# A change to a kernel

A Trainium2 kernel in raw Bass. Each change is traced through the code before it is run; then its result is given, and at the end why.

## The inputs

From the reference program:

~~~python
D_MODEL = 1024
BATCH = 1
SEQ = 512
DEPTH = 1
SB_HEADS = 8
SB_HEAD_DIM = 64
SB_WIDTH = SB_HEADS * SB_HEAD_DIM
SB_BLOCK = 128
GDN_HEADS = 4
GDN_HEAD_DIM = 128
GDN_WIDTH = GDN_HEADS * GDN_HEAD_DIM
GDN_CONV = 4
GDN_CHUNK = 64
D_MIX = SB_WIDTH + GDN_WIDTH
D_IN = 3 * SB_WIDTH + 4 * GDN_WIDTH + 2 * GDN_HEADS
PEER_HEADS = 8
PEER_NKEYS = 128
PEER_EXPERTS = PEER_NKEYS * PEER_NKEYS
PEER_DKEY = 256
PEER_HALF = PEER_DKEY // 2
PEER_TOPK = 16
PEER_TOKEN_BLOCK = 128
EPS = 1e-6
kernel_name = 'hybrid_stickbreak_gdn_peer'
_drawn_inputs = setup_inputs
def setup_inputs(seed: int = 0) -> dict:
    key = jax.random.key(seed)
    ks = jax.random.split(key, 17)
    f32 = jnp.float32
    L = DEPTH
    def nrm(k, shape, scale):
        return jax.random.normal(k, shape, f32) * scale
    def gain(k, shape):
        return 1.0 + 0.02 * jax.random.normal(k, shape, f32)
    dt = jnp.exp(jax.random.uniform(ks[8], (L, GDN_HEADS), f32, math.log(1e-3), math.log(1e-1)))
    return {
        'x': jax.random.normal(ks[0], (BATCH, SEQ, D_MODEL), f32),
        'norm1_g': gain(ks[1], (L, D_MODEL)),
        'w_in': nrm(ks[2], (L, D_MODEL, D_IN), D_MODEL ** -0.5),
        'sb_q_norm_g': gain(ks[3], (L, SB_HEAD_DIM)),
        'sb_k_norm_g': gain(ks[4], (L, SB_HEAD_DIM)),
        'sb_out_norm_g': gain(ks[5], (L, SB_HEAD_DIM)),
        'gdn_conv_w': nrm(ks[6], (L, GDN_CONV, 3 * GDN_WIDTH), GDN_CONV ** -0.5),
        'gdn_a_log': jnp.log(jax.random.uniform(ks[7], (L, GDN_HEADS), f32, 1.0, 16.0)),
        'gdn_dt_bias': dt + jnp.log(-jnp.expm1(-dt)),
        'gdn_out_norm_g': gain(ks[9], (L, GDN_HEAD_DIM)),
        'w_out': nrm(ks[10], (L, D_MIX, D_MODEL), D_MIX ** -0.5),
        'norm2_g': gain(ks[11], (L, D_MODEL)),
        'peer_w_q': nrm(ks[12], (L, D_MODEL, PEER_HEADS * PEER_DKEY), D_MODEL ** -0.5),
        'peer_keys1': nrm(ks[13], (L, PEER_HEADS, PEER_NKEYS, PEER_HALF), PEER_HALF ** -0.5),
        'peer_keys2': nrm(ks[14], (L, PEER_HEADS, PEER_NKEYS, PEER_HALF), PEER_HALF ** -0.5),
        'peer_u': nrm(ks[15], (L, PEER_EXPERTS, D_MODEL), D_MODEL ** -0.5),
        'peer_v': nrm(ks[16], (L, PEER_EXPERTS, D_MODEL), PEER_TOPK ** -0.5),
    }
def setup_inputs(seed=0):
    import zlib
    import numpy as np
    out = dict(_drawn_inputs(seed))
    spreads = {}
    factors = {'sb_q_norm_g': 5.552,
     'sb_k_norm_g': 6.448,
     'sb_out_norm_g': 3.399,
     'gdn_out_norm_g': 15.256,
     'norm2_g': 13.034}
    for name, (base, spread) in spreads.items():
        noise = np.random.default_rng([zlib.crc32(name.encode()), seed]).standard_normal(out[name].shape)
        drawn = base * np.exp(spread * noise) if base else spread * noise
        out[name] = __import__('jax').numpy.asarray(drawn.astype(out[name].dtype))
    for name, factor in factors.items():
        out[name] = (out[name] * factor).astype(out[name].dtype)
    return out
~~~

## The kernel

This version passes the check below. Parts that the changes do not touch are left out, as marked.

~~~python
import math
from contextlib import ExitStack
import concourse.bass as bass
from concourse import mybir
ALU = mybir.AluOpType
ACT = mybir.ActivationFunctionType
AX = mybir.AxisListType
F32 = mybir.dt.float32
I32 = mybir.dt.int32
U32 = mybir.dt.uint32
P = 128
D = 1024
T = 512
NT = T // P
DC = D // P
SBH, SBD = 8, 64
SBW = SBH * SBD
GH, GD = 4, 128
GW = GH * GD
CONV = 4
EPS = 1e-6
COL_GQ, COL_Z = 3 * SBW, 3 * SBW + 3 * GW
COL_AB = COL_Z + GW
PH, NKEYS, HALF, TOPK = 8, 128, 128, 16
NS = 2 * PH
SEL = PH * TOPK
# ... lines 27 to 30 left out
GT = 2
NG = NT // GT
TG = GT * P
BLOCK_COL = {"gq": COL_GQ, "gk": COL_GQ + GW, "gv": COL_GQ + 2 * GW, "z": COL_Z,
             "sq": 0, "sk": SBW, "sv": 2 * SBW}
CHANNELS = ("gq", "gk", "gv")
BLOCKS = [["gk", "gq", "gv", "z", "sk", "sq", "sv"], ["sk", "sq", "sv", "gk", "gq", "gv", "z"]]
WCOLS = 256
NBLK = 2 * len(BLOCKS[0])
NUNIT = 2 * NBLK
WRING = [3, 2]
AT_ONCE = [4, 2, 1, 1]
# ... lines 43 to 45 left out
UH = 2
UK = UH * TOPK
NQ = P // UK
UNITS = NT * PH // UH
# ... lines 50 to 56 stand in the diff
        out.append(m)
        want = len(extra) * (i + 1) // len(main)
        out += extra[j:want]
        j = want
    return out
# ... lines 62 to 68 left out
def recur(t):
    return [("nw", t, 0), ("vn", t, 0), ("os", t, 0), ("on", t, 0)]
def stick(tiles):
    steps = [(t, i) for t in tiles for i in range(SBH // AT_ONCE[t])]
    out = []
    for k in range(len(steps) + 2):
        if k < len(steps):
            out.append(("z",) + steps[k])
        if 1 <= k <= len(steps):
            out.append(("r",) + steps[k - 1])
        if k >= 2:
            out.append(("o",) + steps[k - 2])
    return out
def route(t):
    return [("h2T", t, 0), ("h2T", t, 1), ("q", t, 0), ("q", t, 1), ("s", t, 0), ("q", t, 2), ("s", t, 1),
            ("q", t, 3), ("s", t, 2), ("s", t, 3)]
def first_group():
    after = {0: [("ga", 0, 0)], 1: [("silu", 0, 0), ("ga", 0, 1)], 4: [("silu", 0, 3), ("ss", 0, 0)],
             5: [("silu", 0, 4), ("ga", 0, 2)], 8: [("silu", 0, 7), ("ss", 0, 1)],
             10: [("silu", 0, 9), ("qk", 0, 0), ("qk", 1, 0)], 13: [("mv", 0, 0)], 14: [("mv", 1, 0), ("mk", 0, 0)],
             15: [("mk", 1, 0)], 18: [("sn", 0, 1)], 19: [("sn", 1, 1)], 20: [("sback", 0, 1)],
             21: [("sback", 1, 1)], 22: [("sn", 0, 0)], 23: [("sn", 1, 0)], 24: [("sback", 0, 0)], 25: [("sback", 1, 0)]}
    head, late = [], []
    for u in range(NUNIT):
        at = head if u <= 5 else late
        at.append(("proj", 0, u))
        at += after[u] if u in after else [("silu", 0, u - 1)] if 1 <= u <= 12 else []
    chains = []
# ... lines 97 to 106 stand in the diff
             6: ("sn", 2, 0), 7: ("sn", 3, 0), 8: ("sback", 2, 0), 9: ("sback", 3, 0)}
    for u in range(12):
        out.append(("proj", 1, u))
        if u in norms:
            out.append(norms[u])
    out += stick([2, 3]) + [("osn", 2, 0), ("osn", 3, 0), ("ga", 1, 0)]
    for u in range(12, NUNIT):
        out.append(("proj", 1, u))
# ... lines 115 to 141 stand in the diff
    return at
def banks_of(step, turn):
    kind, t, i = step
    a, b = [(4, 5), (6, 7), (0, 1), (0, 1)][t]
    if kind in ("bc", "os") or kind == "y" and 1 <= i < NL - 1:
        return [a, b]
    if kind in ("kk", "x", "mk", "nw"):
        return [a]
    if kind in ("qk", "y", "mv", "vn"):
        return [b]
    if kind == "z":
# ... lines 153 to 170 stand in the diff
    BEFORE, AT = first_group(), places()
    ORDER = BEFORE + [step for n in sorted(AT) for step in AT[n]]
    USE, filled_so_far, turn = {}, [0] * 8, 0
    for step in ORDER:
        got = banks_of(step, turn)
        for slot, b in enumerate(got):
# ... lines 177 to 183 left out
    with ExitStack() as ctx:
# ... lines 185 to 188 left out
        arena = sb("arena", [P, 203 * KB])
        def at(kb, *shape):
            n = math.prod(shape)
            o = int(kb * KB)
            v = arena[:, o:o + n]
            if len(shape) == 2:
                v = v.rearrange("p (a b) -> p a b", a=shape[0])
            elif len(shape) == 3:
                v = v.rearrange("p (a b c) -> p a b c", a=shape[0], b=shape[1])
            return v
        xs = at(0, NT, D)
        S = at(189, GH, P)
# ... lines 201 to 205 left out
        wab = at(187.5, DC, 2 * GH)
# ... lines 207 to 211 left out
        wbuf = [[at(24 + 8 * i, DC, WCOLS) for i in range(3)], [at(146 + 8 * i, DC, WCOLS) for i in range(2)]]
# ... lines 213 to 218 left out
        ztok = [at(170, GT, GW), at(174, GT, GW)]
        stage = {"sk": [at(142.25, GT, SBW), at(174, GT, SBW)], "sq": [at(146.25, GT, SBW), at(178, GT, SBW)]}
# ... lines 221 to 229 stand in the diff
            return [at(k, GH, P) for k in (i0, i1, i2, i2)]
# ... lines 231 to 241 stand in the diff
        UB, VB = 8, 8
        v_row = [at(16 + 4 * i, D) for i in range(VB)]
        u_row = [at(48 + 4 * i, D) for i in range(UB)]
        zrows = [at(80, UK * ZG), at(84.5, UK * ZG)]
        eid = [at(89 + 0.5 * i, SEL).bitcast(U32) for i in range(2)]
        gates = [at(90 + 0.5 * i, SEL) for i in range(2)]
# ... lines 248 to 257 left out
        g2b = at(106, D)
        qs = [at(110, NS, P), at(122, NS, P)]
        h2T = at(118, DC, P)
        iota = sb("iota", [P, TOPK])
        ident = sb("ident", [P, P])
# ... lines 263 to 272 left out
        st = sb("st", [P, 4, 32])
# ... lines 274 to 277 left out
        psum = ctx.enter_context(nc.psum_tensor("psum", [P, 8, 512], F32))
        bank = [psum[:, i] for i in range(8)]
# ... lines 280 to 282 left out
        w_block_in = [[sem(f"w{g}{i}_in") for i in range(WRING[g])] for g in range(NG)]
        x_in = [sem(f"x{t}_in") for t in range(NT)]
        res_in = [sem(f"res{t}_in") for t in range(NT)]
        bank_full = [sem(f"bank{b}_full") for b in range(8)]
        bank_read = [sem(f"bank{b}_read") for b in range(8)]
# ... lines 288 to 294 left out
        def filled(kind, t, i=0, slot=0):
            b, n = USE[kind, t, i, slot]
            return bank_full[b], n
        def read(kind, t, i=0, slot=0):
            b, n = USE[kind, t, i, slot]
            return bank_read[b], n
        def bank_for(kind, t, i=0, slot=0):
# ... lines 302 to 309 left out
        block = ctx.enter_context(nc.Block())
# ... lines 311 to 321 stand in the diff
                w_block(0, b)
            for b in range(WRING[0], NBLK):
                w_block(0, b)
                if b == WRING[0]:
                    sp.wait_ge(*filled("ht", 0, DC - 1))
# ... lines 327 to 350 stand in the diff
            for b in range(NBLK):
                w_block(1, b)
# ... lines 353 to 369 stand in the diff
                for q in range(NQ):
                    sp.dma_start(out_d[q * UK:(q + 1) * UK, i], xs[q::NQ, i]).then_inc(s["stored"], 16)
            sp.wait_ge(s["stored"], 16 * NQ * NT)
        @block.gpsimd
        def _(pool):
# ... lines 375 to 379 left out
            tri(ident[:], ones[:], ALU.is_equal, 0, 1, -1, 0.0).then_inc(s["ident_rdy"], 1)
# ... lines 381 to 411 left out
            def gather_u(i, c):
                n = i * SEL + c
                if c % TOPK == 0:
                    pool.wait_ge(s["eid_rdy"], i * PH + c // TOPK + 1)
# ... lines 416 to 429 left out
            pool.wait_ge(*filled("wo", 1, 1))
            for n in range(NT * SEL + UK):
                k, j = divmod(n, UK)
# ... lines 433 to 440 stand in the diff
                    pool.wait_ge(*filled("q", 1, 3))
# ... lines 442 to 444 left out
        def _(pe):
# ... lines 446 to 450 left out
            def project(g, u):
                name, part, k = unit(g, u)
                slot, b = u // 2 % WRING[g], u // 2
                ps = claim("proj", g, u)
                if k == 0:
                    pe.wait_ge(w_block_in[g][slot], 16 * (b // WRING[g] + 1))
# ... lines 457 to 464 left out
                mm.then_inc(filled("proj", g, u)[0], 1)
            def gate_steps(g, i):
                if i == 0:
                    ps = claim("ga", g, 0)
                    pe.wait_ge(s["wab_in"], 16)
# ... lines 470 to 608 left out
            def step_(kind, t, i):
# ... lines 610 to 619 left out
                elif kind == "ss":
# ... lines 621 to 626 left out
                    mm.then_inc(filled("ss", t, i)[0], 1)
                elif kind == "sback":
# ... lines 629 to 633 left out
                    mm.then_inc(filled("sback", t, i)[0], 1)
                elif kind in ("z", "r", "o"):
                    attention(kind, t, i)
                elif kind == "mix":
# ... lines 638 to 640 left out
                    else:
                        pe.wait_ge(s["on_rdy"], t + 1)
# ... lines 643 to 645 left out
                    mm.then_inc(filled("mix", t, i)[0], 1)
                elif kind == "wo":
                    ps = claim("wo", t, i)
                    for a in range(2):
                        pe.wait_ge(*read("mix", t, a))
                    if i == 0:
                        pe.wait_ge(s["wout_in"], 16 * DC * (t // GT + 1))
                    for c in range(DC):
                        mm = pe.matmul(ps, mixT[t][:, c], w_out_s[t // GT][c][:, i * 512:(i + 1) * 512], start=c == 0, stop=c == DC - 1)
                    mm.then_inc(filled("wo", t, i)[0], 1)
                elif kind == "h2T":
# ... lines 657 to 663 stand in the diff
                    if i == 0:
                        pe.wait_ge(s["wq_in"], 16 * DC * (t // GT + 1))
                        for a in range(2):
                            pe.wait_ge(*read("h2T", t, a))
# ... lines 668 to 672 left out
                elif kind == "s":
                    ps = claim("s", t, i)
                    pe.wait_ge(*read("q", t, i))
                    pe.wait_ge(s["keys_in"], 16 * (t // GT + 1))
# ... lines 677 to 683 stand in the diff
                if j == 0:
                    if k % (SEL // UK) == 0:
# ... lines 686 to 690 left out
                        for half in range(2):
                            pe.wait_ge(*read("wo", i, half))
# ... lines 693 to 711 left out
            for n in range(NT * SEL + UK):
                for step in AT.get(n, []):
                    step_(*step)
                k, j = divmod(n, UK)
                if k >= 1 and j % NQ == NQ - 1:
                    rows(k - 1, j - NQ + 1)
# ... lines 718 to 724 stand in the diff
                    (ggc[:], gdn_out_norm_g[0].rearrange("(p o) -> p o", o=1))]
            for i, g in enumerate((sb_q_norm_g, sb_k_norm_g, sb_out_norm_g)):
                for half in range(2):
                    pars.append((sgc[half * SBD:(half + 1) * SBD, i:i + 1], g[0].rearrange("(p o) -> p o", o=1)))
            for dst, src in pars:
                act.dma_start(dst, src).then_inc(s["par_in"], 16)
            act.wait_ge(s["g1_in"], 16)
            def gate_steps(g, i):
# ... lines 733 to 738 stand in the diff
                    act.activation(gt2[:, tiles], gt2[:, tiles], ACT.Exp)
                    act.activation(gt3[:, tiles], ab[:, tiles, GH:], ACT.Exp, scale=-1.0)
                    act.drain()
# ... lines 742 to 747 stand in the diff
                    act.activation(ekd[:, tiles], sums[:, 1], ACT.Exp)
# ... lines 749 to 751 left out
            def projected(g, u):
                name, part, k = unit(g, u)
                ps = bank_for("proj", g, u)[:, 0:TG]
                act.wait_ge(*filled("proj", g, u))
                if name in CHANNELS:
# ... lines 757 to 759 left out
                    ins = act.copy(raw[g][n % 2][:, CONV - 1:], ps)
                elif name == "z":
                    ins = act.activation(ztok[g][:, k, part * WCOLS:(part + 1) * WCOLS], ps, ACT.Silu)
                else:
                    dst = sv[g] if name == "sv" else stage[name][g]
                    ins = act.copy(dst[:, k, part * WCOLS:(part + 1) * WCOLS], ps)
                ins.then_inc(read("proj", g, u)[0], 1)
            def silu(g, u):
                name, part, k = unit(g, u)
                n = UNITS_DONE.index(("proj", g, u))
                act.wait_ge(s["conv_done"], n + 1)
                dst = {"gk": gkT, "gq": gqT, "gv": gvT}[name][g][:, 2 * part + k]
                act.activation(dst, conv[g][n % 2], ACT.Silu).then_inc(s["silu_done"], 1)
            def attention(kind, t, i):
                n, g = STICKS.index((t, i)), t // GT
# ... lines 775 to 780 stand in the diff
                    act.activation(e, bank_for("z", t, i)[:, 0:width], ACT.Abs)
# ... lines 782 to 785 left out
                elif kind == "r":
# ... lines 787 to 789 left out
                    act.activation(wts[g][n % 2][:, 0:width], bank_for("z", t, i)[:, 0:width], ACT.Exp).then_inc(read("z", t, i)[0], 1)
# ... lines 791 to 795 left out
            def step_(kind, t, i):
# ... lines 797 to 809 left out
                elif kind == "ss":
                    act.drain()
                    if i:
                        act.wait_ge(*filled("ss", t, 0))
# ... lines 814 to 820 left out
                elif kind == "sback":
                    act.wait_ge(*filled("sback", t, i))
                    act.activation((skT if i else sqT)[g][:, :, t % GT * P:(t % GT + 1) * P], heads(bank_for("sback", t, i)), ACT.Copy,
                                   scale=sgc[:, i:i + 1]).then_inc(read("sback", t, i)[0], 1)
                elif kind in ("z", "r", "o"):
                    attention(kind, t, i)
                elif kind == "bc":
# ... lines 828 to 832 left out
                    for h in range(GH):
                        ins = act.activation(decT[t][:, h], decT[t][:, h], ACT.Exp, bias=ngc[:, t, h:h + 1])
                    ins.then_inc(s["dec_rdy"], 1)
                elif kind == "mk":
# ... lines 837 to 839 left out
                    for h in range(GH):
                        act.activation(kd[t][:, h], ps[:, h], ACT.Copy, scale=ekd[:, t, h:h + 1])
                        ins = act.activation(kbe[t][:, h], ps[:, h], ACT.Copy, scale=nbe[:, t, h:h + 1])
                    ins.then_inc(read("mk", t)[0], 1)
                elif kind == "mv":
                    act.wait_ge(s["gate_dve"], 3 * g + 2)
                    act.wait_ge(*filled("mv", t))
                    for h in range(GH):
                        ins = act.activation(vb[t][:, h], heads(bank_for("mv", t))[:, h], ACT.Copy, scale=beta[:, t, h:h + 1])
# ... lines 849 to 852 left out
                elif kind == "os":
# ... lines 854 to 857 left out
                    act.copy(og[g][:, t % GT], bank_for("os", t)).then_inc(read("os", t)[0], 1)
                elif kind == "osn":
# ... lines 860 to 862 left out
                    act.activation(osb_sq[t], osb[g][:, t % GT], ACT.Square).then_inc(s["osq_rdy"], 1)
                elif kind == "mix":
                    act.wait_ge(*filled("mix", t, i))
                    if t == 3 and i == 0:
                        act.wait_ge(*filled("wo", 2, 1))
                    gain = ggc[:] if i else sgc[:, 2:3]
                    act.activation(mixT[t][:, 4 * i:4 * i + 4], heads(bank_for("mix", t, i)), ACT.Copy, scale=gain
                                   ).then_inc(read("mix", t, i)[0], 1)
                elif kind == "h2T":
                    act.wait_ge(*filled("h2T", t, i))
                    if t and i == 0:
                        act.wait_ge(*filled("q", t - 1, 3))
                    act.copy(h2T[:, 4 * i:4 * i + 4], heads(bank_for("h2T", t, i))).then_inc(read("h2T", t, i)[0], 1)
                elif kind == "q":
                    act.wait_ge(*filled("q", t, i))
                    if t >= 2:
                        act.wait_ge(s["picked"], (t - 1) * PH)
                    act.copy(qs[t % 2][:, 4 * i:4 * i + 4], heads(bank_for("q", t, i))).then_inc(read("q", t, i)[0], 1)
                elif kind == "s":
                    act.wait_ge(*filled("s", t, i))
                    act.copy(qs[t % 2][:, 4 * i:4 * i + 4], heads(bank_for("s", t, i))).then_inc(read("s", t, i)[0], 1)
# ... lines 884 to 889 left out
            def finish(i):
                act.wait_ge(s["v_free"], SEL * (i + 1))
                for half in range(2):
                    ins = act.copy(xs[:, i, half * 512:(half + 1) * 512], bank[6 + half])
                ins.then_inc(s["y_out"], 1)
            def load_h2(i):
                act.wait_ge(s["h2_rdy"], i + 1)
                if i:
                    act.wait_ge(s["u_free"], i * SEL)
                else:
# ... lines 900 to 906 stand in the diff
                act.wait_ge(s["dots_rdy"], k + 1)
                act.activation(gel[:, c], dots[:, c], ACT.Gelu).then_inc(s["gel_rdy"], 1)
            for step in BEFORE:
                step_(*step)
            for n in range(NT * SEL + 1):
                i, c = divmod(n, SEL)
                if i and c == 0 and i < NT:
# ... lines 914 to 919 stand in the diff
                    soft(SOFT[n])
                for step in AT.get(n, []):
                    step_(*step)
            finish(NT - 1)
        @block.vector
        def _(dve):
# ... lines 926 to 941 left out
            def scale_x(g):
# ... lines 943 to 950 left out
                dve.tensor_scalar(xn[g][:, 1], xn[g][:, 1], sc[:, 1:2], None, ALU.mult).then_inc(s["xn_rdy"], 1)
            def conv_unit(g, u):
                name, part, k = unit(g, u)
# ... lines 954 to 959 left out
                dve.wait_ge(*read("proj", g, u))
# ... lines 961 to 967 left out
                for j in range(1, CONV):
                    dve.drain()
                    ins = dve.scalar_tensor_tensor(c, r[:, j:j + TG], w[:, j:j + 1], c, ALU.mult, ALU.add)
# ... lines 971 to 1008 left out
                dve.tensor_copy(st[:, 3, 0:n], bank_for("ss", g, i)[:, 0:n]).then_inc(read("ss", g, i)[0], 1)
# ... lines 1010 to 1018 left out
            def norm_heads(v, sq, extra):
                ss, rs = st[:, 3, 0:SBH], st[:, 0, 0:SBH]
# ... lines 1021 to 1037 left out
            def delta(kind, t, i):
# ... lines 1039 to 1046 left out
                    dve.tensor_tensor(decT[t], heads(bank_for("bc", t)), causal_add[:].unsqueeze(1).to_broadcast([P, GH, P]), ALU.add
                                      ).then_inc(read("bc", t)[0], 1)
                    dve.wait_ge(s["silu_done"], 12 * g + 4)
                    dve.wait_ge(*filled("bc", t, 0, 1))
                    dve.tensor_tensor(kbT[t], gkT[g][:, :, tile_], heads(bank_for("bc", t, 0, 1)), ALU.mult
                                      ).then_inc(read("bc", t, 0, 1)[0], 1)
# ... lines 1053 to 1055 left out
                    dve.tensor_tensor(AT_[t], heads(bank_for("kk", t)), decT[t], ALU.mult).then_inc(read("kk", t)[0], 1)
                elif kind == "qk":
# ... lines 1058 to 1060 left out
                    dve.tensor_tensor(attnT[t], heads(bank_for("qk", t)), decT[t], ALU.mult).then_inc(read("qk", t)[0], 1)
# ... lines 1062 to 1077 left out
                elif kind == "os":
                    dve.wait_ge(*filled("os", t, 0, 1))
# ... lines 1080 to 1082 left out
                    dve.tensor_tensor(S, S, heads(bank_for("os", t, 0, 1)), ALU.add).then_inc(read("os", t, 0, 1)[0], 1)
                    dve.drain()
                    dve.engine_nop().then_inc(s["s_rdy"], 1)
                elif kind == "on":
                    ss, rs = st[:, 3, 0:GH], st[:, 0, 0:GH]
                    dve.wait_ge(*read("os", t))
                    dve.wait_ge(s["rs_rdy"], 2 * g + 2)
                    for u in range(unit_of(g, "z", 0, 0), unit_of(g, "z", 1, 1) + 1):
                        dve.wait_ge(*read("proj", g, u))
# ... lines 1092 to 1099 left out
                    for h in range(GH):
                        c = slice(h * GD, (h + 1) * GD)
                        ins = dve.scalar_tensor_tensor(og[g][:, t % GT, c], og[g][:, t % GT, c], rs[:, h:h + 1], ztok[g][:, t % GT, c],
                                                       ALU.mult, ALU.mult)
# ... lines 1104 to 1119 stand in the diff
                    scale_x(t)
                elif kind == "proj" and unit(t, i)[0] in CHANNELS:
# ... lines 1122 to 1131 left out
                elif kind == "osn":
                    dve.wait_ge(s["osq_rdy"], t + 1)
                    norm_heads(osb[g][:, t % GT], osb_sq[t], 1.0).then_inc(s["osn_rdy"], 1)
                elif kind == "wo":
                    dve.wait_ge(*filled("wo", t, i))
                    dve.wait_ge(res_in[t], 16)
                    xv = xs[:, t, i * 512:(i + 1) * 512]
# ... lines 1139 to 1144 stand in the diff
            def top16(out, idx, vals, left):
                for o, i_, v, l_ in zip(out, idx, vals, left):
# ... lines 1147 to 1153 left out
                    dve.max(o[:, 8:16], l_)
                dve.drain()
# ... lines 1156 to 1170 stand in the diff
                top16([best], [pos], [cand], [crest])
                dve.drain()
# ... lines 1173 to 1178 stand in the diff
                for e, q in ((eq1, pos1), (eq2, pos2)):
                    dve.tensor_tensor(e, q.unsqueeze(2).to_broadcast([P, TOPK, TOPK]), idb16, ALU.is_equal)
                dve.drain()
                for e, a in ((eq1, 0), (eq2, 1)):
                    dve.tensor_tensor(e, e, topi[:, a].unsqueeze(1).to_broadcast([P, TOPK, TOPK]), ALU.mult)
                dve.drain()
                dve.tensor_reduce(id1, eq1, AX.X, ALU.add)
                dve.tensor_reduce(id2, eq2, AX.X, ALU.add)
                dve.drain()
                dve.scalar_tensor_tensor(into_id[:, c], id1, float(NKEYS), id2, ALU.mult, ALU.add).then_inc(s["eid_rdy"], 1)
                if h % UH == UH - 1:
                    k = (t * PH + h) // UH
                    if k >= 2 * PH // UH:
# ... lines 1192 to 1197 stand in the diff
                dve.wait_ge(s["e_out"], k + 1)
                dve.tensor_reduce(esum[:, 0:UH], v, AX.X, ALU.add)
                dve.drain()
                dve.reciprocal(erec[:, 0:UH], esum[:, 0:UH])
# ... lines 1202 to 1213 left out
                dve.tensor_tensor(zrows[k % 2].rearrange("p (g x) -> p g x", x=ZG)[:, :, 0:NQ].rearrange("p (a b) x -> p a b x", a=NQ),
                                  wT.rearrange("p (a b) -> p a b", a=NQ).unsqueeze(3).to_broadcast([P, NQ, UK // NQ, NQ]),
                                  quarter.unsqueeze(1).unsqueeze(1).to_broadcast([P, NQ, UK // NQ, NQ]),
                                  ALU.mult).then_inc(s["z_rdy"], 1)
# ... lines 1218 to 1224 stand in the diff
                if i and c == 0:
                    dve.wait_ge(s["h2p_rdy"], i + 1)
                dve.wait_ge(u_in[n % UB], 16 * (n // UB + 1))
                dve.tensor_tensor_reduce(u_row[n % UB], u_row[n % UB], h2p, 1.0, 0.0, ALU.mult, ALU.add,
                                         dots[:, c:c + 1]).then_inc(s["u_free"], 1)
                if c % UK == UK - 1:
                    dve.drain()
# ... lines 1232 to 1239 stand in the diff
_OUTS = ((1, T, D), "float32")
def kernel(**inputs):
    import numpy as _np
    import concourse.bacc as _bacc
# ... lines 1244 to 1256 stand in the diff
        args.append(nc.dram_tensor(f"in_{name}", v.shape, _mybir.dt.from_np(v.dtype), kind="ExternalInput").ap())
    out = nc.dram_tensor("out_0", _OUTS[0], _mybir.dt.from_np(_np.dtype(_OUTS[1])), kind="ExternalOutput").ap()
    layer_kernel(nc, *args, out)
    r = _run(nc, [arrays], core_ids=[0])
    return r.results[0]["out_0"]
~~~

## The check

Each version is built for the chip and then run in the instruction-level simulator with its race detector on. The run must end, and the outputs must be finite and agree with the reference within bounds. A version can fail by a data race, a semaphore race, a deadlock, NaN or inf, wrong values, a read of memory that it has not written, or a refusal by the build. The simulator fills memory that was never written with NaN and refuses most reads of bytes that still belong to an earlier tile. The race detector takes semaphore waits and drains, with what follows from them, as order. Queue order serves between TensorE's matmuls and transposes, except in the row-tile case below; on another engine it does not order a compute instruction's write after an earlier compute instruction's read, whatever the distance. It also counts as data races, when nothing orders them, two engines on one PSUM bank and 32-partition quadrant, reads included; two matmuls from different row tiles of one tiling mode into one bank and quadrant; and two Pool instructions in which different Q7 cores both read or both write the same 16 partitions, the cores being counted from each operand's start partition. A wait on an engine's compute instruction covers its earlier compute instructions. Most reads of SBUF or PSUM bytes last written under another tensor's name are refused, padding included.

## Change 1, to the kernel above

~~~diff
--- before.py
+++ after.py
@@ -50,7 +50,9 @@
 ZG, ZW = 36, 32
 CHOOSE_AT, CHOOSE_EVERY = SEL - 15, 14
 CHOSEN = {max((i - 1) * SEL + CHOOSE_AT + CHOOSE_EVERY * h, h): (i, h) for i in range(NT) for h in range(PH)}
-SOFT = {n + 1: (i * PH + h) // UH for n, (i, h) in CHOSEN.items() if h % UH == UH - 1}
+PARTS = 3
+PART_AT = {n + part: (i, h, part) for n, (i, h) in CHOSEN.items() for part in range(PARTS)}
+SOFT = {n + 2: (i * PH + h) // UH for n, (i, h) in CHOSEN.items() if h % UH == UH - 1}
 def spread(main, extra):
     out, j = [], 0
     for i, m in enumerate(main):
@@ -97,10 +99,14 @@
     for a, b in zip(inverse(0), inverse(1)):
         chains += [a, b]
     out = [("ht", 0, i) for i in range(DC)] + head + spread(late, chains)
-    out += spread(stick([0, 1]), recur(0) + recur(1))
-    out += [("osn", 0, 0), ("mix", 0, 0), ("mix", 0, 1), ("osn", 1, 0), ("wo", 0, 0), ("wo", 0, 1), ("n2", 0, 0)]
-    out += [("mix", 1, 0), ("mix", 1, 1), ("wo", 1, 0)] + route(0)[:2] + [("wo", 1, 1), ("n2", 1, 0)]
-    return out + route(0)[2:] + route(1)
+    out += [("z", 0, 0), ("z", 0, 1), ("nw", 0, 0), ("r", 0, 0), ("vn", 0, 0), ("r", 0, 1), ("o", 0, 0), ("os", 0, 0),
+            ("o", 0, 1), ("on", 0, 0), ("osn", 0, 0), ("z", 1, 0), ("z", 1, 1), ("nw", 1, 0), ("mix", 0, 1),
+            ("r", 1, 0), ("vn", 1, 0), ("mix", 0, 0), ("r", 1, 1), ("o", 1, 0), ("wo", 0, 0), ("z", 1, 2), ("o", 1, 1),
+            ("wo", 0, 1), ("n2", 0, 0), ("z", 1, 3), ("r", 1, 2), ("os", 1, 0), ("r", 1, 3), ("o", 1, 2), ("o", 1, 3)]
+    out += route(0)[:2] + [("on", 1, 0), ("osn", 1, 0), ("q", 0, 0), ("mix", 1, 1), ("mix", 1, 0), ("s", 0, 0), ("wo", 1, 0),
+                           ("choose", 0, 0), ("wo", 1, 1), ("n2", 1, 0), ("q", 0, 1), ("s", 0, 1), ("q", 0, 2), ("s", 0, 2),
+                           ("q", 0, 3), ("s", 0, 3)]
+    return out + route(1)
 def second_group():
     out = [("ht", 1, i) for i in range(DC)]
     norms = {2: ("sn", 2, 1), 3: ("sn", 3, 1), 4: ("sback", 2, 1), 5: ("sback", 3, 1),
@@ -115,27 +121,27 @@
         if 13 <= u <= 24:
             out.append(("silu", 1, u - 1))
         out += {13: [("ga", 1, 1)], 16: [("ss", 1, 0)], 17: [("ga", 1, 2)], 20: [("ss", 1, 1)]}.get(u, [])
+    mixed = [[("mix", t, 0), ("mix", t, 1), ("wo", t, 0), ("wo", t, 1)] for t in (2, 3)]
     for t in (2, 3):
         steps = inverse(t)
-        out += steps[:2] + [("qk", t, 0)] + steps[2:8] + [("mv", t, 0)] + steps[8:12] + [("mk", t, 0)] + steps[12:]
+        out += steps[:2] + [("qk", t, 0), ("mv", t, 0), ("mk", t, 0)] + steps[2:10]
+        out += steps[10:] if t == 2 else spread(steps[10:], mixed[0])
         out += recur(t)
-    out += [("mix", 2, 0), ("mix", 2, 1), ("wo", 2, 0), ("wo", 2, 1)]
-    out += [("mix", 3, 0), ("mix", 3, 1), ("wo", 3, 0), ("wo", 3, 1)]
+    out += mixed[1]
     cost = {"ht": 0.4, "proj": 1.5, "silu": 0.0, "ga": 0.5, "ss": 0.7, "sn": 0.9, "sback": 0.6, "o": 0.5, "bc": 1.2,
             "kk": 0.8, "qk": 0.8, "mk": 0.6, "mv": 0.6, "nw": 0.8, "os": 1.2, "on": 1.2, "mix": 0.6, "wo": 2.2}
     return [(step, cost.get(step[0], 1.0)) for step in out]
-BEGIN, END = 27, 205
+BEGIN, END = 25, 207
 def places():
     at = {}
     steps = second_group()
-    free = [n for n in range(BEGIN, END) if n not in CHOSEN]
     total, done = sum(c for _, c in steps), 0.0
     for step, c in steps:
-        at.setdefault(free[int(done / total * len(free))], []).append(step)
+        at.setdefault(BEGIN + int(done / total * (END - BEGIN)), []).append(step)
         done += c
     at.setdefault(END + 1, []).append(("n2", 2, 0))
     for j, step in enumerate(route(2)):
-        at.setdefault(END + 7 + 2 * j, []).append(step)
+        at.setdefault(END + 9 + 3 * j, []).append(step)
     at.setdefault(2 * SEL + 64, []).append(("n2", 3, 0))
     for j, step in enumerate(route(3)):
         at.setdefault(2 * SEL + 86 + 2 * j, []).append(step)
@@ -153,18 +159,19 @@
         return [i % 2 + (0 if t < GT else 2)]
     if kind == "o":
         return [i % 2 + (2 if t < GT else 0)]
-    if kind in ("h2T", "q", "s") or kind in ("mix", "wo") and t < GT:
+    if kind in ("mix", "wo") and t < GT:
+        return [(a, b)[i]]
+    if kind in ("h2T", "q", "s"):
         return [turn % 4]
     if kind in ("mix", "wo") or kind == "sback" and t >= GT:
         return [2 + turn % 2]
     if kind in ("ht", "proj", "ss", "sback") or kind == "ga" and i != 1:
         return [turn % 4 if t == 0 or kind == "sback" else 2 + turn % 2]
     return []
-def layer_kernel(nc, x, norm1_g, w_in, sb_q_norm_g, sb_k_norm_g, sb_out_norm_g, gdn_conv_w, gdn_a_log,
+def layer_kernel(nc, x, norm1_g, w_in, w_ab, sb_q_norm_g, sb_k_norm_g, sb_out_norm_g, gdn_conv_w, gdn_a_log,
                  gdn_dt_bias, gdn_out_norm_g, w_out, norm2_g, peer_w_q, keys_t, peer_u, peer_v, out):
     x_d = x[0].rearrange("(t p) d -> p t d", p=P)
     out_d = out[0].rearrange("(t p) d -> p t d", p=P)
-    w_in_d = w_in[0].rearrange("(c p) n -> p c n", p=P)
     w_out_d = w_out[0].rearrange("(c p) n -> p c n", p=P)
     w_q_d = peer_w_q[0].rearrange("(c p) n -> p c n", p=P)
     u_d, v_d = peer_u[0], peer_v[0]
@@ -221,9 +228,9 @@
         squares = [at(150.25, SBW), at(182, SBW)]
         gsq = [at(152.25, GH, TG), at(178, GH, TG)]
         sqT = [at(174, SBH // 2, TG), at(170, SBH // 2, TG)]
-        ez = [[at(68, 512), at(70, 512)], [at(174, 512), at(176, 512)]]
-        sp_ = [[at(72, 512), at(74, 512)], [at(178, 512), at(180, 512)]]
-        wts = [[at(76, 512), at(78, 512)], [at(182, 512), at(184, 512)]]
+        ez = [[at(126, 512), at(128, 512)], [at(174, 512), at(176, 512)]]
+        sp_ = [[at(130, 512), at(132, 512)], [at(178, 512), at(180, 512)]]
+        wts = [[at(134, 512), at(136, 512)], [at(182, 512), at(184, 512)]]
         osb = [at(178, GT, SBW), at(130, GT, SBW)]
         og = [at(182, GT, GW), at(134, GT, GW)]
         def of_tiles(i0, i1, i2):
@@ -231,11 +238,11 @@
         decT, kbT, AT_, TI, XW = (of_tiles(48 + 2 * i, 58 + 2 * i, 138 + 2 * i) for i in range(5))
         TT, qdT, attnT, kd, kbe, vb, nwT = (of_tiles(96 + 2 * i, 80 + 2 * i, 148 + 2 * i) for i in range(7))
         nv = of_tiles(110, 94, 182)
-        og_sq = [at(k, GW) for k in (8, 12, 184, 184)]
-        osb_sq = [at(k, SBW) for k in (10, 14, 184, 184)]
+        og_sq = [at(k, GW) for k in (10, 14, 184, 184)]
+        osb_sq = [at(k, SBW) for k in (8, 12, 184, 184)]
         mixT = [at(k, DC, P) for k in (8, 12, 118, 118)]
-        h2 = [at(k, D) for k in (80, 102, 102, 102)]
-        w_out_s = [[at(48 + 4 * c, D) for c in range(DC)], [at(170 + 4 * c, D) for c in range(DC)]]
+        h2 = at(102, D)
+        w_out_s = [[at(48 + 4 * c, D) for c in range(DC)], [at(k, D) for k in (194.5, 198.5, 178, 110, 114, 162, 166, 170)]]
         w_q_s = [[at(16 + 8 * c if c < 4 else 138 + 8 * (c - 4), NS * HALF) for c in range(DC)],
                  [at(138 + 8 * c, NS * HALF) for c in range(DC)]]
         keysT = at(130, NS, NKEYS)
@@ -311,11 +318,11 @@
         @block.sync
         def _(sp):
             def w_block(g, b):
-                c0 = BLOCK_COL[BLOCKS[g][b // 2]] + (b % 2) * WCOLS
+                block_ = BLOCK_COL[BLOCKS[g][b // 2]] // WCOLS + b % 2
                 slot = b % WRING[g]
                 if b >= WRING[g]:
                     sp.wait_ge(*filled("proj", g, 2 * (b - WRING[g]) + 1))
-                sp.dma_start(wbuf[g][slot], w_in_d[:, :, c0:c0 + WCOLS]).then_inc(w_block_in[g][slot], 16)
+                sp.dma_start(wbuf[g][slot], w_in[block_]).then_inc(w_block_in[g][slot], 16)
             for t in range(GT):
                 sp.dma_start(xn[0][:, t], x_d[:, t]).then_inc(x_in[t], 16)
             for b in range(WRING[0]):
@@ -327,24 +334,23 @@
                     sp.wait_ge(*filled("ht", 0, DC - 2))
                     for t in range(GT):
                         sp.dma_start(xs[:, t], x_d[:, t]).then_inc(res_in[t], 16)
-            sp.dma_start(keysT, keys_t[0].rearrange("a d n -> d a n")).then_inc(s["keys_in"], 16)
-            sp.wait_ge(*filled("proj", 0, NUNIT - 1))
-            for c in range(4):
-                sp.dma_start(w_q_s[0][c], w_q_d[:, c]).then_inc(s["wq_in"], 16)
-            sp.wait_ge(*filled("sback", 1, 0))
-            for c in range(4, DC):
-                sp.dma_start(w_q_s[0][c], w_q_d[:, c]).then_inc(s["wq_in"], 16)
+            for c in range(5, DC):
+                sp.dma_start(w_out_s[0][c], w_out_d[:, c]).then_inc(s["wout_in"], 16)
             sp.wait_ge(*filled("y", 0, NL - 1))
             sp.wait_ge(*filled("y", 1, NL - 1))
             for t in range(GT):
                 sp.wait_ge(*read("qk", t))
+            for c in range(5):
+                sp.dma_start(w_out_s[0][c], w_out_d[:, c]).then_inc(s["wout_in"], 16)
+            sp.wait_ge(*filled("proj", 0, NUNIT - 1))
+            sp.wait_ge(*filled("sback", 1, 0))
             for c in range(DC):
-                if c == 5:
-                    for i in range(SBH // AT_ONCE[1]):
-                        sp.wait_ge(*filled("o", 1, i))
-                sp.dma_start(w_out_s[0][c], w_out_d[:, c]).then_inc(s["wout_in"], 16)
+                sp.dma_start(w_q_s[0][c], w_q_d[:, c]).then_inc(s["wq_in"], 16)
             sp.wait_ge(*filled("os", 0))
             sp.dma_start(g2b, norm2_g[0].partition_broadcast(P)).then_inc(s["g2_in"], 16)
+            for i in range(SBH // AT_ONCE[1]):
+                sp.wait_ge(*filled("o", 1, i))
+            sp.dma_start(keysT, keys_t[0].rearrange("a d n -> d a n")).then_inc(s["keys_in"], 16)
             sp.wait_ge(*filled("q", 1, 3))
             for t in range(GT, NT):
                 sp.dma_start(xn[1][:, t - GT], x_d[:, t]).then_inc(x_in[t], 16)
@@ -353,17 +359,27 @@
                 if b == 4:
                     for t in range(GT, NT):
                         sp.dma_start(xs[:, t], x_d[:, t]).then_inc(res_in[t], 16)
+            for i in (SBH // AT_ONCE[3] - 2, SBH // AT_ONCE[3] - 1):
+                sp.wait_ge(*filled("o", 3, i))
+            sp.wait_ge(*filled("ss", 1, 1))
+            for c in range(5):
+                if c == 3:
+                    sp.wait_ge(s["picked"], PH)
+                sp.dma_start(w_out_s[1][c], w_out_d[:, c]).then_inc(s["wout_in"], 16)
+            sp.wait_ge(*filled("mk", 3))
+            sp.wait_ge(*filled("mv", 3))
+            sp.wait_ge(*read("qk", 3))
+            for c in range(5, DC):
+                sp.dma_start(w_out_s[1][c], w_out_d[:, c]).then_inc(s["wout_in"], 16)
             sp.wait_ge(*filled("os", 3))
             sp.wait_ge(*read("os", 3, 0, 1))
-            for c in range(4):
+            sp.wait_ge(s["on_rdy"], NT)
+            for c in (0, 1, 2, 6):
                 sp.dma_start(w_q_s[1][c], w_q_d[:, c]).then_inc(s["wq_in"], 16)
-            sp.wait_ge(s["on_rdy"], NT)
-            for c in range(DC):
-                sp.dma_start(w_out_s[1][c], w_out_d[:, c]).then_inc(s["wout_in"], 16)
             sp.wait_ge(*filled("mix", 3, 1))
             sp.dma_start(keysT, keys_t[0].rearrange("a d n -> d a n")).then_inc(s["keys_in"], 16)
             sp.wait_ge(*filled("wo", 3, 1))
-            for c in range(4, DC):
+            for c in (3, 4, 5, 7):
                 sp.dma_start(w_q_s[1][c], w_q_d[:, c]).then_inc(s["wq_in"], 16)
             for i in range(NT):
                 sp.wait_ge(s["y_out"], i + 1)
@@ -433,8 +449,6 @@
                 if n < NT * SEL:
                     gather_u(*divmod(n, SEL))
                 if n == UK // 2:
-                    pool.wait_ge(s["h2p_rdy"], 1)
-                    pool.wait_ge(*filled("h2T", 0, 1))
                     pool.memset(zrows[0], 0.0)
                     pool.memset(zrows[1], 0.0).then_inc(s["z_clear"], 1)
                 if k == 1 and j == 0:
@@ -657,7 +671,7 @@
                     ps = claim("h2T", t, i)
                     pe.wait_ge(s["h2_rdy"], t + 1)
                     for c in range(4):
-                        mm = pe.transpose(ps[:, c * P:(c + 1) * P], h2[t][:, (4 * i + c) * P:(4 * i + c + 1) * P], ident[:])
+                        mm = pe.transpose(ps[:, c * P:(c + 1) * P], h2[:, (4 * i + c) * P:(4 * i + c + 1) * P], ident[:])
                     mm.then_inc(filled("h2T", t, i)[0], 1)
                 elif kind == "q":
                     ps = claim("q", t, i)
@@ -677,7 +691,7 @@
                     for j in range(4 * i, 4 * i + 4):
                         mm = pe.matmul(ps[:, j % 4 * NKEYS:(j % 4 + 1) * NKEYS], qs[t % 2][:, j], keysT[:, j], start=True, stop=True)
                     mm.then_inc(filled("s", t, i)[0], 1)
-                else:
+                elif kind in ("bc", "kk", "qk", "x", "y", "mk", "mv", "nw", "vn", "os"):
                     delta(kind, t, i)
             def rows(k, j):
                 i = k * UK // SEL
@@ -718,7 +732,7 @@
         @block.scalar
         def _(act):
             act.dma_start(g1c[:], norm1_g).then_inc(s["g1_in"], 16)
-            act.dma_start(wab, w_in_d[:, :, COL_AB:COL_AB + 2 * GH]).then_inc(s["wab_in"], 16)
+            act.dma_start(wab, w_ab).then_inc(s["wab_in"], 16)
             pars = [(cwc[:], gdn_conv_w),
                     (abc[:, 0:GH], gdn_a_log[0].partition_broadcast(P)),
                     (abc[:, GH:2 * GH], gdn_dt_bias[0].partition_broadcast(P)),
@@ -733,6 +747,7 @@
                 tiles = of(g)
                 if i == 1:
                     act.wait_ge(s["par_in"], 16 * len(pars))
+                    act.preload_act_table_set("natural_log_exp_and_others")
                     if g == 0:
                         act.activation(ea, abc[:, 0:GH], ACT.Exp)
                     act.wait_ge(s["gate_dve"], 3 * g + 1)
@@ -742,6 +757,7 @@
                     act.activation(gt2[:, tiles], gt2[:, tiles], ACT.Ln, bias=1.0).then_inc(s["gate_act"], 1)
                 elif i == 2:
                     act.wait_ge(*filled("ga", g, 2))
+                    act.preload_act_table_set("natural_log_exp_and_others")
                     sums = bank_for("ga", g, 2)[:, 0:3 * GT * GH].rearrange("p (a t h) -> p a t h", a=3, t=GT)
                     act.mul(ngc[:, tiles], sums[:, 0], -1.0)
                     act.activation(egc[:, tiles], sums[:, 0], ACT.Exp)
@@ -775,6 +791,8 @@
                 width = (t + 1) * AT_ONCE[t] * P
                 if kind == "z":
                     e = ez[g][n % 2][:, 0:width]
+                    if n == 0:
+                        act.preload_act_table_set("natural_log_exp_and_others")
                     act.wait_ge(*filled("z", t, i))
                     if n >= 2:
                         act.wait_ge(s["sp_rdy"], n - 1)
@@ -900,7 +918,7 @@
                     for b in (4, 5):
                         act.wait_ge(bank_read[b], BEFORE_USES[b])
                 for half in range(2):
-                    ins = act.copy(bank[4 + half], h2[i][:, half * 512:(half + 1) * 512])
+                    ins = act.copy(bank[4 + half], h2[:, half * 512:(half + 1) * 512])
                 ins.then_inc(s["h2p_rdy"], 1)
             def gelu(k):
                 c = slice(k % (SEL // UK) * UK, (k % (SEL // UK) + 1) * UK)
@@ -914,6 +932,7 @@
                     load_h2(i)
                 if n and n % UK == 0:
                     gelu(n // UK - 1)
+                    act.preload_act_table_set("natural_log_exp_and_others")
                 if i and c == UK:
                     finish(i - 1)
                 if n in SOFT:
@@ -1104,16 +1123,16 @@
                     ins.then_inc(s["on_rdy"], 1)
             def norm2(t):
                 xt = xs[:, t]
-                if t >= 2:
+                if t >= 1:
                     dve.wait_ge(s["h2p_rdy"], t)
                     dve.wait_ge(*filled("h2T", t - 1, 1))
                 if t == 0:
                     dve.wait_ge(s["g2_in"], 16)
                 dve.drain()
-                dve.tensor_tensor_reduce(h2[t], xt, xt, 1.0, 0.0, ALU.mult, ALU.add, st[:, 3, 0:1])
+                dve.tensor_tensor_reduce(h2, xt, xt, 1.0, 0.0, ALU.mult, ALU.add, st[:, 3, 0:1])
                 dve.drain()
                 rsqrt(st[:, 0, 0:1], st[:, 3, 0:1], 1.0 / D, EPS)
-                dve.scalar_tensor_tensor(h2[t], xt, st[:, 0, 0:1], g2b, ALU.mult, ALU.mult).then_inc(s["h2_rdy"], 1)
+                dve.scalar_tensor_tensor(h2, xt, st[:, 0, 0:1], g2b, ALU.mult, ALU.mult).then_inc(s["h2_rdy"], 1)
             def step_(kind, t, i):
                 g = t // GT
                 if kind == "ht" and i == 0:
@@ -1139,6 +1158,9 @@
                     dve.tensor_tensor(xv, xv, bank_for("wo", t, i), ALU.add).then_inc(read("wo", t, i)[0], 1)
                 elif kind == "n2":
                     norm2(t)
+                elif kind == "choose":
+                    for part in range(PARTS):
+                        choose(0, 0, part)
                 elif kind in ("bc", "kk", "qk", "x", "y", "os", "on"):
                     delta(kind, t, i)
             idb16 = iota[:].unsqueeze(1).to_broadcast([P, TOPK, TOPK])
@@ -1156,15 +1178,17 @@
                 for o, i_, v, l_ in zip(out, idx, vals, left):
                     ins = dve.max_index(i_[:, 8:16], o[:, 8:16], l_)
                 return ins
-            def choose(t, h):
-                c = slice(h * TOPK, (h + 1) * TOPK)
-                into_id, into_gate = eid[t % 2], gates[t % 2]
+            def choose_pairs(t, h):
                 dve.wait_ge(*read("s", t, h // 2))
                 dve.drain()
                 sc_ = [qs[t % 2][:, 2 * h + a] for a in range(2)]
                 top16([top[:, 0], top[:, 1]], [topi[:, 0], topi[:, 1]], sc_, [rest[:, 0], rest[:, 1]])
                 dve.drain()
                 dve.engine_nop().then_inc(s["picked"], 1)
+            def choose_best(t, h):
+                c = slice(h * TOPK, (h + 1) * TOPK)
+                into_gate = gates[t % 2]
+                dve.drain()
                 dve.tensor_tensor(cand.rearrange("p (a b) -> p a b", a=TOPK), top[:, 0].unsqueeze(2).to_broadcast([P, TOPK, TOPK]),
                                   top[:, 1].unsqueeze(1).to_broadcast([P, TOPK, TOPK]), ALU.add)
                 dve.drain()
@@ -1173,6 +1197,10 @@
                 ins = dve.tensor_scalar(into_gate[:, c], best, best[:, 0:1], None, ALU.subtract)
                 if h % UH == UH - 1:
                     ins.then_inc(s["best_rdy"], 1)
+            def choose_rows(t, h):
+                c = slice(h * TOPK, (h + 1) * TOPK)
+                into_id = eid[t % 2]
+                dve.drain()
                 dve.tensor_scalar(pos1, pos, 4, None, ALU.logical_shift_right)
                 dve.tensor_scalar(pos2, pos, TOPK - 1, None, ALU.bitwise_and)
                 dve.drain()
@@ -1192,6 +1220,13 @@
                         dve.wait_ge(s["v_free"], (k - 2 * PH // UH + 1) * UK)
                     dve.drain()
                     dve.transpose(eidT[k % (2 * PH // UH)], into_id[:, (h - UH + 1) * TOPK:(h + 1) * TOPK]).then_inc(s["eidT_rdy"], 1)
+            def choose(t, h, part):
+                if part == 0:
+                    choose_pairs(t, h)
+                elif part == 1:
+                    choose_best(t, h)
+                else:
+                    choose_rows(t, h)
             def weigh(k):
                 c = slice(k * UK % SEL, k * UK % SEL + UK)
                 v = gates[k * UK // SEL % 2][:, c].rearrange("p (h k) -> p h k", h=UH)
@@ -1218,7 +1253,6 @@
             dve.memset(S, 0.0).then_inc(s["s_rdy"], 1)
             for step in BEFORE:
                 step_(*step)
-            choose(0, 0)
             dve.wait_ge(s["h2p_rdy"], 1)
             for n in range(NT * SEL):
                 i, c = divmod(n, SEL)
@@ -1232,8 +1266,8 @@
                     dve.engine_nop().then_inc(s["dots_rdy"], 1)
                 for step in AT.get(n, []):
                     step_(*step)
-                if n in CHOSEN and n:
-                    choose(*CHOSEN[n])
+                if n in PART_AT and PART_AT[n][:2] != (0, 0):
+                    choose(*PART_AT[n])
                 if c % UK == 1 and n >= UK:
                     weigh(n // UK - 1)
             weigh(UNITS - 1)
@@ -1244,13 +1278,16 @@
     from concourse import mybir as _mybir
     from concourse.bass_utils import run_bass_kernel_spmd as _run
     a = {k: _np.asarray(v) for k, v in inputs.items()}
+    w = a["w_in"][0].reshape(DC, P, -1).transpose(1, 0, 2)
+    a["w_in"] = w[:, :, :COL_AB].reshape(P, DC, COL_AB // WCOLS, WCOLS).transpose(2, 0, 1, 3)
+    a["w_ab"] = w[:, :, COL_AB:]
     a["norm1_g"] = a["norm1_g"][0].reshape(DC, P).T
     a["gdn_conv_w"] = a["gdn_conv_w"][0].reshape(CONV, 3 * GH, P).transpose(2, 1, 0)
     keys = _np.stack([a.pop("peer_keys1")[0], a.pop("peer_keys2")[0]], 1)
     a["keys_t"] = keys.reshape(1, NS, NKEYS, HALF).transpose(0, 1, 3, 2)
     nc = _bacc.Bacc("TRN2", target_bir_lowering=False, num_devices=1)
     arrays, args = {}, []
-    for name in ("x", "norm1_g", "w_in", "sb_q_norm_g", "sb_k_norm_g", "sb_out_norm_g", "gdn_conv_w", "gdn_a_log",
+    for name in ("x", "norm1_g", "w_in", "w_ab", "sb_q_norm_g", "sb_k_norm_g", "sb_out_norm_g", "gdn_conv_w", "gdn_a_log",
                  "gdn_dt_bias", "gdn_out_norm_g", "w_out", "norm2_g", "peer_w_q", "keys_t", "peer_u", "peer_v"):
         v = _np.ascontiguousarray(a[name])
         arrays[f"in_{name}"] = v
~~~

### Trace

**Step 1. Hunks in order.**
- `PARTS`, `PART_AT`, `SOFT` at `n + 2`: `choose` is split over three loop trips.
- `first_group`: a hand-written order replaces the spread of `stick` and `recur`; `("choose", 0, 0)` is a new step.
- `second_group`: `mv`/`mk` move ahead of the `x`/`y` chain; tile 2's mix/wo is spread into tile 3's chain.
- `places`: 25..207; route(2) at `END + 9 + 3*j`.
- `banks_of`: early mix/wo use banks 4/5 and 6/7.
- `w_in` is laid out on the host; `w_ab` is a new input.
- `ez`, `sp_`, `wts` of group 0 move from 68..80 to 126..138 KB.
- `og_sq` and `osb_sq` swap; `h2` becomes one buffer at 102; `w_out_s[1]` is scattered.
- Sync queue: w_out, w_q and keys loads are reordered.
- Pool: two waits before the `zrows` memset go.
- PE: `delta` gets a kind list. ACT: table preloads. DVE: `norm2` waits from t=1.

**Step 2. Host layout.** `COL_AB` = 1536+1536+512 = 3584, which is 14*256. `w` is [128, 8, 3592]; the slice reshapes to (128, 8, 14, 256), then to (14, 128, 8, 256). `w_in[block_]` is [128, 8, 256], the shape of `wbuf`. For gq, b%2=1: 1536//256+1 = 7, columns 1792 onward, as before. `w_ab` is [128, 8, 8], like `wab`. Argument order matches the name tuple.

**Step 3. PART_AT keys.** `CHOSEN` has n = 0, 1, 13, 27, 41, 55, 69, 83 for tile 0 and 113, 127, ..., 211 for tile 1. Does (0,0) at 0, 1, 2 collide with (0,1) at 1, 2, 3? The later entries overwrite 1 and 2, leaving (0,1) whole and only key 0 for (0,0), which `[:2] != (0, 0)` skips. The `choose` step runs its three parts in BEFORE. Other heads are 14 apart.
Unit 0's `best_rdy` comes at n=2, `soft` at n=3, `weigh(0)` at n=33. Unit 4: head (1,1) at 127..129, `soft` at 129, `weigh(4)` at 193 by `n // UK - 1` = 5-1... corrected: 161//32-1 = 4, so `weigh(4)` is at 161. Both orders hold. Head 2's rows arrive at n=15, before gather 32; head 7's at 85, before 112. Each new part starts with `dve.drain()`, and no `weigh` falls between parts (n mod 32 is never 0 or 1 for n≥32).

**Step 4. One h2 buffer.** Could `norm2(1)` overwrite tile 0 before ACT copies it? It waits `h2p_rdy` ≥ 1 and `filled("h2T", 0, 1)`. Could that wait deadlock? Between `step_(*step)` over BEFORE and the loop no `load_h2(0)` stands, and the loop calls it only for i≥1, yet the passing DVE needs `h2p_rdy` ≥ 1. The call must therefore be inside ACT's step code; its place is left out. If it is at `n2` of tile 0, its waits are `h2_rdy` ≥ 1 and `bank_read[4]`, `bank_read[5]` at `BEFORE_USES`. With the new bank rule the last uses of banks 4 and 5 are `wo(0,0)` and `wo(0,1)`, both before `n2(0)`; tile 1 stays on 6 and 7 and routes on 0..3. That is satisfiable. `n2(2)` at 208 needs `h2p_rdy` 2, given at n=128; `n2(3)` at 320 needs 3, given at 256.
The bytes 102..106 were `kd[0]` and `kbe[0]`; DVE's `os` step for tile 0, ahead of `norm2(0)`, waits `filled("os", 0, 0, 1)`, the later of the two fills of os(0).

**Step 5. Banks 6 and 7.** DVE now reads `wo(1)` there, and PE later accumulates output rows there. PE's `h2T(1,0)` waits `h2_rdy` ≥ 2, which DVE gives after both `wo(1)` adds, so the reads precede the rows. `claim` orders the remaining fills.

**Step 6. Attention order.** Sticks are n=0..5. For n=4, z(1,2) on bank 0 follows r(1,0), which frees that bank; r(1,2) follows o(1,0), freeing `wts` slot 0. For n=5, z(1,3) follows r(1,1), and r(1,3) follows o(1,1). os(0) precedes vn(1), so S is ready. Every visible wait names an earlier list item, leaving no cycle.

**Step 7. Squares and mixT.** `mix(0,1)` comes first and writes 10..12, where `og_sq[0]` now lies; PE waited `on_rdy` 1, after DVE's norm read it. `mix(0,0)` writes 8..10, over `osb_sq[0]`, after osn. Its PE wait line is left out. The swap matches the new order.

**Step 8. Group 0 loads.** `w_out_s[0][5..7]` fill 68..80 after projection 21 only. The printed former tenants, `ez`, `sp_` and `wts`, have moved; decT to XW end at 68. Chunks 0..4 keep the waits on both last `y` and both `qk` reads. `w_q_s[0]` now waits for everything it did before. `keysT` at 130..138 follows all four o(1,i), thus all PE reads of `sp_` and `wts`. `qs[1]` at 122..130 is written after `filled("q", 1, 0)`, behind r, whose inputs DVE made from `ez`. Other group 0 homes are left out. s(0,0) needs `keys_in`, issued after o(1,3), which the list places earlier.

**Step 9. Group 1 loads.** `w_out_s[1]` covers 194.5..202.5 (under 203), 178..182, 110..118 and 162..174.
- 110..118 is `qs[0]`; `picked` ≥ 8 follows tile 0's last score read at n=83, after drain and nop. Route(2)'s `q` rewrites it only after PE passes wo(3,1).
- 178..182 held `sp_[1]` and `gsq[1]` (4*256 floats, 4 KB); o(3,6), o(3,7) and ss(1,1) close PE's reads.
- 162..174 waits mk(3), mv(3) and the qk read; `sqT[1]` at 170 is dead by o(3).
- `wo(2,0)` needs 256 of `wout_in`; its chunks need mk(3), placed before it. No cycle.
- `w_q_s[1]` 0, 1, 2, 6 are 138..162 and 186..194, disjoint from every w_out chunk; S at 189 waits the last os. Blocks 3, 4, 5, 7 wait wo(3,1).

**Step 10. Early mv and mk.** Tiles 2 and 3 share `vb`, `kd`, `kbe`. ACT's copies for tile 3 wait fills that PE issues after os(2). The Trainium skill's TensorE page says matmuls start and complete in program order, so tile 2's reads are over. `mixT[3]` waits `filled("wo", 2, 1)`.

**Step 11. Pool memset.** The `zrows` are 80..89 and formerly met `h2[0]`, now gone. Tile 1's operands there end by os(1), before wo(1,1), which Pool awaits. `choose(0,0)` writes `eid` at 89 and `gates` at 90 after `read("s", 0, 0)`, also behind os(1).

**Step 12. Rest.** PE's kind list holds every delta kind. Route(2): s(2,0) is at 228 and s(2,3) at 243; choose(2,0) is at 241 and head 6 at 325. Preloads name the set holding exp and ln. The ScalarE page warns that a missing function gives garbage without a fault, unless the back end places loads; Gelu and Silu depend on that placement, as earlier. The preload call's signature is not printed.

**Step 13. Weighing.** No printed line shows a fault. The riskiest new access is the single `h2`, closed by `if t >= 1:` with `h2p_rdy` and `h2T`; next is the early load at 68..80, whose unseen tenants remain open. The forecast is a pass.

Verdict before the run: it passes the check (chance of passing: 80 in 100).

### Result

The version passed the check. It also gave the right result on a Trainium2 chip.

## Why change 1 passed

A near version failed with a data race:

~~~text
RaceCondition: Single-core race (core 0)
WRITE(arena) without proper synchronization with prior op READ(arena) which is DVE instruction #269, but this WRITE is only synchronized with DVE instructions through #268.
Prior Instruction I-10149 : DVE TensorReduce out=[dt.float32@st_set+96:[[128, 128], [1, 8]]] in=[dt.float32@arena_set+2560:[[51968, 128], [64, 8], [1, 64]]] op=AluOpType.add axis=AxisListType.X 
Current Instruction I-8922 : ACT Activation wait:S[bank5_full]>=13 out=[dt.float32@arena_set+2560:[[51968, 128], [1, 512]]] in=[dt.float32@psum_set+2560:[[4096, 128], [1, 512]], 0, dt.float32@ggc_set:[[1, 128], [1, 1]], 0] func=ActivationFunctionType.Copy  update:S[bank5_read]++1
~~~

From that version to this one (the hunks that bear on the fault; 5 others are left out):

~~~diff
--- before.py
+++ after.py
@@ -239,8 +239,8 @@
         TT, qdT, attnT, kd, kbe, vb, nwT = (of_tiles(96 + 2 * i, 80 + 2 * i, 148 + 2 * i) for i in range(7))
         nv = of_tiles(110, 94, 182)
-        og_sq = [at(k, GW) for k in (8, 12, 184, 184)]
-        osb_sq = [at(k, SBW) for k in (10, 14, 184, 184)]
+        og_sq = [at(k, GW) for k in (10, 14, 184, 184)]
+        osb_sq = [at(k, SBW) for k in (8, 12, 184, 184)]
         mixT = [at(k, DC, P) for k in (8, 12, 118, 118)]
-        h2 = [at(k, D) for k in (80, 102, 102, 102)]
+        h2 = at(102, D)
         w_out_s = [[at(48 + 4 * c, D) for c in range(DC)], [at(k, D) for k in (194.5, 198.5, 178, 110, 114, 162, 166, 170)]]
         w_q_s = [[at(16 + 8 * c if c < 4 else 138 + 8 * (c - 4), NS * HALF) for c in range(DC)],
~~~

The new order in `first_group` puts `("mix", 0, 1)` before `("mix", 0, 0)`. `mixT[0]` starts at 8 KB, so `mix(0,1)` writes 10..12 KB (arena element 2560) out of bank 5. Before it, PE waits `pe.wait_ge(s["on_rdy"], t + 1)`. ACT then waits only for PE's fill, so it is ordered behind DVE's `on` and not behind `osn`.

The near version had `osb_sq[0]` at 10. Its message pairs DVE TensorReduce #269, eight heads of 64 at arena+2560, which is the `osn` reduction. The other access is ACT's Copy scaled by `ggc_set` that waits `bank5_full`. DVE is covered through #268, likely the `on_rdy` instruction.

This version has `og_sq` at `(10, 14, ...)` and `osb_sq` at `(8, 12, ...)`. `mix(0,1)` now overwrites squares of `on`, whose use ends before `on_rdy`. `mix(0,0)` overwrites the `osn` squares, and its PE wait is left out. Tile 1 has the same layout at 12 and 14.

In the kernel before the change, `osb_sq[0]` was also at 10, but `mix(0,0)` came first on PE, so its wait (likely on `osn_rdy`) covered `mix(0,1)` too. The deciding rule comes from the message and the check: a write after another engine's read needs semaphore order.

The trace in hindsight. The forecast was right. Step 7 decided it: "The swap matches the new order" names the bytes, the `on_rdy` wait and the reordered mixes. Its `mix(0,0)` half rests on a left-out wait, and it does not work out tile 1.

Step 3 says "Other heads are 14 apart"; heads 1 and 2 of tile 0 start at 1 and 13, 12 apart, and 83 to 113 is 30. Its conclusion survives.

Step 4's "The call must therefore be inside ACT's step code" is an inference about left-out lines, not a reading of them. Step 13 ranks the single `h2` as riskiest, while the near run broke at the squares of step 7. The pass settles for the checker its doubt about unseen tenants at 68..80.

To carry over. When two steps that write halves of one buffer are reordered, check for each half which earlier tenant lies under it and whether that half's own semaphore wait covers the tenant's last read on the other engine.
